# A change to a kernel

A Trainium2 kernel in Tile. Each change is traced through the code before it is run; then its result is given, and at the end why.

## The inputs

From the reference program:

~~~python
D_MODEL = 2048
BATCH = 1
SEQ = 256
DEPTH = 2
CHUNK = 64
Q_BLOCK = 128
N_MIXERS = 2
CONV_WIDTH = 31
N_HEADS = 16
QK_NOPE_DIM = 128
QK_ROPE_DIM = 64
V_HEAD_DIM = 128
Q_LORA_RANK = 512
KV_LORA_RANK = 512
D_FF = 4 * D_MODEL
ROPE_THETA = 10000.0
NORM_EPS = 1e-6
LN_EPS = 1e-5
N_CONV_LAYERS = (DEPTH + 1) // 2
N_MLA_LAYERS = DEPTH // 2
kernel_name = "hybrid_conformer_conv_mla_sqrelu_trunk"
_drawn_inputs = setup_inputs
def setup_inputs(seed: int = 0) -> dict:
    key = jax.random.key(seed)
    ks = iter(jax.random.split(key, 32))
    f32 = jnp.float32
    def dense(shape, fan_in):
        return jax.random.normal(next(ks), shape, f32) * (fan_in ** -0.5)
    def gain(shape):
        return 1.0 + 0.02 * jax.random.normal(next(ks), shape, f32)
    def bias(shape):
        return 0.02 * jax.random.normal(next(ks), shape, f32)
    Nc, Nm, D = N_CONV_LAYERS, N_MLA_LAYERS, D_MODEL
    x = jax.random.normal(next(ks), (BATCH, SEQ, D), f32)
    positions = jnp.broadcast_to(jnp.arange(SEQ, dtype=jnp.int32)[None, :], (BATCH, SEQ))
    return {
        "x": x,
        "positions": positions,
        "norm_mixer_g": gain((DEPTH, D)),
        "norm_mlp_g": gain((DEPTH, D)),
        "conv_w_pw1": dense((Nc, D, 2 * D), D),
        "conv_b_pw1": bias((Nc, 2 * D)),
        "conv_w_dw": dense((Nc, CONV_WIDTH, D), CONV_WIDTH),
        "conv_b_dw": bias((Nc, D)),
        "conv_ln_g": gain((Nc, D)),
        "conv_ln_b": bias((Nc, D)),
        "conv_w_pw2": dense((Nc, D, D), D),
        "conv_b_pw2": bias((Nc, D)),
        "mla_w_in": dense((Nm, D, Q_LORA_RANK + KV_LORA_RANK + QK_ROPE_DIM), D),
        "mla_q_norm_g": gain((Nm, Q_LORA_RANK)),
        "mla_kv_norm_g": gain((Nm, KV_LORA_RANK)),
        "mla_w_q_up": dense((Nm, Q_LORA_RANK, N_HEADS * (QK_NOPE_DIM + QK_ROPE_DIM)), Q_LORA_RANK),
        "mla_w_kv_up": dense((Nm, KV_LORA_RANK, N_HEADS * (QK_NOPE_DIM + V_HEAD_DIM)), KV_LORA_RANK),
        "mla_w_o": dense((Nm, N_HEADS * V_HEAD_DIM, D), N_HEADS * V_HEAD_DIM),
        "mlp_w1": dense((DEPTH, D, D_FF), D),
        "mlp_w2": dense((DEPTH, D_FF, D), D_FF),
        "final_norm_g": gain((D,)),
    }
def setup_inputs(seed=0):
    import zlib
    import numpy as np
    out = dict(_drawn_inputs(seed))
    spreads = {}
    factors = {'norm_mixer_g': 4.019,
     'conv_b_pw1': 4.105,
     'conv_ln_g': 3.94,
     'conv_ln_b': 4.626,
     'conv_b_pw2': 2.671,
     'mla_q_norm_g': 8.0,
     'mla_kv_norm_g': 8.0,
     'final_norm_g': 2.905}
    for name, (base, spread) in spreads.items():
        noise = np.random.default_rng([zlib.crc32(name.encode()), seed]).standard_normal(out[name].shape)
        drawn = base * np.exp(spread * noise) if base else spread * noise
        out[name] = __import__('jax').numpy.asarray(drawn.astype(out[name].dtype))
    for name, factor in factors.items():
        out[name] = (out[name] * factor).astype(out[name].dtype)
    return out
~~~

## The kernel

This version passes the check below. Parts that the changes do not touch are left out, as marked.

~~~python
import math
from contextlib import ExitStack
from fractions import Fraction
import concourse.bass as bass
import concourse.tile as tile
from concourse import mybir
from concourse._compat import with_exitstack
from concourse.masks import make_identity
F32 = mybir.dt.float32
F32R = mybir.dt.float32r
BF16 = mybir.dt.bfloat16
I32 = mybir.dt.int32
AF = mybir.ActivationFunctionType
ALU = mybir.AluOpType
AX = mybir.AxisListType
P = 128
D = 2048
KC = D // P
T = 2
S = T * P
FF = 4 * D
NB = 512
NNB = D // NB
W = 31
PAD = W - 1
H = 16
DN = 128
DR = 64
DV = 128
QR = 512
KR = 512
CHUNK = 64
PARTS = 4
PAD_CONST = 24
PAD_VECS = 16
PAD_SMALL = 8
PAD_RIGHT = 40
PAD_XT = 16
PAD_ASIDE = 16
PAD_KV = 48
PAD_STATS = 48
PAD_O = 16
WB = 6
LOOK = WB // 2 - 1
LAST_PE = 18
BUT_ONE_PE = 8
SIDE = 2
LAST_SIDE = (3, 6, 6)
JOIN = 14
LEAD = 7
# ... lines 51 to 57 stand in the diff
N_WARM = 14
N_WARM_LN = (4, 20, 6)
TOKENS_AT = 3
EPS = 1e-6
LN_EPS = 1e-5
SCALE = (DN + DR) ** -0.5
NEG = -1.0e30
TWO_PI = 2.0 * math.pi
def two_pi_parts(n, bits=6):
    rest = Fraction("6.283185307179586476925286766559005768394338798750")
    parts, lsb = [], Fraction(1, 8)
    for _ in range(n):
        q = (rest // lsb) * lsb
        parts.append(float(q))
        rest -= q
        lsb /= 1 << bits
    return parts
PI_PARTS = two_pi_parts(9)
@with_exitstack
def trunk_kernel(
    ctx: ExitStack,
    tc: tile.TileContext,
    x: bass.AP,
    positions: bass.AP,
    norm_mixer_g: bass.AP,
    norm_mlp_g: bass.AP,
    conv_w_pw1: bass.AP,
    conv_b_pw1: bass.AP,
    conv_w_dw: bass.AP,
    conv_b_dw: bass.AP,
    conv_ln_g: bass.AP,
    conv_ln_b: bass.AP,
    conv_w_pw2: bass.AP,
    conv_b_pw2: bass.AP,
    mla_w_in: bass.AP,
    mla_q_norm_g: bass.AP,
    mla_kv_norm_g: bass.AP,
    mla_w_q_up: bass.AP,
    mla_w_kv_up: bass.AP,
    mla_w_o: bass.AP,
    mlp_w1: bass.AP,
    mlp_w2: bass.AP,
    final_norm_g: bass.AP,
    inv_freq: bass.AP,
    out: bass.AP,
):
    nc = tc.nc
    PSUM = bass.MemoryType.PSUM
    const = ctx.enter_context(tc.tile_pool(name="const", bufs=1))
    main = ctx.enter_context(tc.tile_pool(name="main", bufs=1))
    wpool = ctx.enter_context(tc.tile_pool(name="wpool", bufs=2))
    small = ctx.enter_context(tc.tile_pool(name="small", bufs=1))
    psum, psum_cx = {}, [ExitStack()]
    def repool(name, **banks):
        psum_cx[0].close()
        psum_cx[0] = ExitStack()
        psum.clear()
        for kind, n in banks.items():
            psum[kind] = psum_cx[0].enter_context(tc.tile_pool(name=kind + name, bufs=n, space=PSUM, reuse_waits="tile"))
    ctx.callback(lambda: psum_cx[0].close())
    const.tile([P, PAD_CONST], F32, name="pad_const")
    small.tile([P, PAD_SMALL], F32, tag="pad_small", name="pad_small", bufs=1)
    edge = ctx.enter_context(tc.tile_pool(name="edge", bufs=1, side="right"))
    pad_right = edge.tile([P, PAD_RIGHT], F32, name="pad_right")
    nc.gpsimd.memset(pad_right, 0.0)
    uid = [0]
    def nm(s):
        uid[0] += 1
        return f"{s}_{uid[0]}"
    def acc_tile():
        return psum["acc"].tile([P, NB], F32, tag="acc", name=nm("acc"))
    def tr_tile():
        return psum["tr"].tile([P, NB], F32, tag="tr", name=nm("tr")) if "tr" in psum else acc_tile()
    def load(srcs, nj, pool=None):
        shape = [P, nj, sum(src.shape[-1] for src in srcs)]
        if pool is None:
            raw = wpool.tile(shape, F32, tag="raw", name=nm("raw"), bufs=3)
        else:
            raw = pool.tile(shape, F32, tag="more", name=nm("raw"), bufs=1)
        at = 0
# ... lines 138 to 141 left out
    def split_half(raw, h, eng):
# ... lines 143 to 146 left out
        nc.scalar.activation(hi, raw[:, js, :], AF.Copy)
# ... lines 148 to 166 left out
    def hi_part(ps, hi, scale=1.0):
        nc.scalar.activation(hi, ps, AF.Copy, scale=scale)
    def lo_part(ps, hi, lo, scale=None):
        if scale is None:
# ... lines 171 to 201 left out
    def to_T(src, k0, hi, lo, gain, pt=None):
        pt = pt if pt is not None else tr_tile()
# ... lines 204 to 261 left out
    xh = lambda k: xt[k // 4][:, k % 4, :S]
# ... lines 263 to 265 left out
    xh_kt = lambda k, t: xh(k)[:, t * P : (t + 1) * P]
    xl_kt = lambda k, t: xl(k)[:, t * P : (t + 1) * P]
    def residual_stage(last, gain, r_scale=None):
        ssq = small.tile([P, T, NNB], F32, tag="ssq", name=nm("ssq"), bufs=2) if last else None
        def add(n, ps, t):
            sl = slice(n * NB, (n + 1) * NB)
            if r_scale is None:
# ... lines 273 to 278 left out
        def prepare(n, only=None):
            sl = slice(n * NB, (n + 1) * NB)
            if last:
                if gain is not None:
                    for j in range(2):
                        to_T(xs, 4 * n + 2 * j, xh, xl, gain)
                for t in range(T) if only is None else [only]:
                    nc.scalar.activation(spare[-1](), xs[:, t, sl], AF.Square, accum_out=ssq[:, t, n : n + 1])
        return ssq, add, prepare
    def product_A(w, k_lo, nk, hi, lo, add, prepare, blocks=range(NNB), due=(), finish=None, before=None):
        due = list(due)
        for n in blocks:
            ps = [acc_tile() for _ in range(T)]
            n_end = 3 if finish is not None and n == blocks[-1] else 0
# ... lines 293 to 306 left out
                if u == 0 and n_end:
                    before()
            if n_end:
                for t in range(T):
                    for u in range(nk // 4 - n_end, nk // 4):
                        products(u, t)
                    add(n, ps, t)
                    prepare(n, t)
                    finish(t)
            else:
                for t in range(T):
                    add(n, ps, t)
                due.append(n)
        while due:
            prepare(due.pop(0))
    NPAIR = FF // P // PARTS // 2
    A11, A22, A12, S3, S1, S2, S4 = range(7)
    class Unit:
        def __init__(self, src, nj, chunks):
            self.src, self.nj, self.chunks = src, nj, chunks
    class Chunk:
        def __init__(self, prep, run, after=(), now=None, ahead=None):
            self.prep, self.run, self.after, self.now, self.ahead = prep, run, after, now, ahead
    def hi_lo(n):
        hi = wpool.tile([P, n, NB], F32R, tag="hi", name=nm("hi"), bufs=WB)
        lo = wpool.tile([P, n, NB], F32R, tag="lo", name=nm("lo"), bufs=WB)
        return [hi, lo]
    def split_into(parts, src):
        nc.scalar.activation(parts[0], src, AF.Copy)
        nc.vector.tensor_tensor(parts[1], src, parts[0].bitcast(F32), op=ALU.subtract)
    def stream(chunks, todo, blocked, pool):
        units = list(dict.fromkeys(unit for unit, _ in chunks))
        raws, parts, homes = {}, {}, {}
        def start(home):
            if len(raws) < len(units):
                unit = units[len(raws)]
                homes[unit] = home
                raws[unit] = load([unit.src], unit.nj, home)
        done = [0]
        def next_step():
            if todo and (todo[0] not in blocked or blocked[todo[0]]()):
                todo.pop(0)()
        def prep():
            n = done[0]
            if n == len(chunks):
                return
            done[0] += 1
            unit, c = chunks[n]
            unit.chunks[c].prep(raws[unit], parts.setdefault(unit, {}))
            if done[0] < len(chunks):
                unit, c = chunks[done[0]]
                if unit.chunks[c].ahead is not None:
                    unit.chunks[c].ahead(raws[unit])
                unit, c = chunks[n]
            if c == unit.last_read:
                start(homes[unit])
        for home in (None, None, None, pool):
            start(home)
        for n, (unit, c) in enumerate(chunks):
            chunk = unit.chunks[c]
            while done[0] < min(n + WB, len(chunks)):
                for _ in range(2 if len(todo) > 4 else 1):
                    next_step()
                prep()
            if done[0] == len(chunks):
                for fn in todo[: 2 if n < len(chunks) - 1 else None]:
                    todo.remove(fn)
                    fn()
            chunk.run(parts[unit])
            if chunk.now is not None:
                chunk.now()
            todo += chunk.after
        while todo:
            todo.pop(0)()
    def mlp(layer, ssq, next_gain, finish=None, before=None, last_w1=None):
        w1, w2 = mlp_w1[layer], mlp_w2[layer]
        r2 = small.tile([P, T], F32, tag="r2", name=nm("r2"), bufs=2)
        made_stage, pre, first_tiles, blocked, n_s, sums_left = [], [], {}, {}, [0], []
        def u_tile():
            return first_tiles.pop("u", None) or mp.tile([P, 2, S], F32, tag="U", name=nm("U"), bufs=N_U)
# ... lines 387 to 392 stand in the diff
                ps = []
                def chunk(h):
                    def prep(raw, parts):
                        parts[h] = [a.rearrange("p a (j n) -> p (a j) n", n=P) for a in hi_lo(2)]
                        split_into(parts[h], raw[:, 8 * h : 8 * h + 8, :])
                    def run(parts):
                        if not ps:
# ... lines 400 to 411 stand in the diff
                    def out():
                        if b == 0:
                            held["u"] = u_tile()
                        nc.scalar.activation(held["u"][:, b, :], ps[0], AF.Relu)
                    if h == 0:
                        return Chunk(prep, run)
                    return Chunk(prep, run, [square, forms, part] + extra if b == 1 else [], now=out)
                unit = Unit(rows(w1, 0, KC, ((q * NPAIR + p) * 2 + b) * P, P), KC, [chunk(h) for h in range(2)])
                unit.last_read = 1
                return unit
            def square():
                n_s[0] += 1
                v = held["u"]
                if p in sevens:
                    held["f"] = f = f_tile()
                    nc.scalar.activation(f[:, 0:4, :].rearrange("p (b t) n -> p b (t n)", b=2), v, AF.Square)
                    held["src"], shape = f[:, 1:8, :], [P, 7, P]
                else:
                    nc.scalar.activation(v, v, AF.Square)
                    held["src"], shape = v, [P, 2, S]
                held["hl"] = [mp.tile(shape, F32R, tag="s" + c, name=nm("s" + c), bufs=N_S) for c in "hl"]
            def forms():
                if p in sevens:
                    f = held["f"]
                    nc.vector.tensor_tensor(
                        f[:, 4:6, :], f[:, 0:1, :].broadcast_to([P, 2, P]), f[:, 1:3, :], op=ALU.subtract
                    )
                    nc.vector.tensor_tensor(f[:, 6, :], f[:, 1, :], f[:, 5, :], op=ALU.subtract)
                    nc.vector.tensor_tensor(f[:, 7, :], f[:, 3, :], f[:, 6, :], op=ALU.subtract)
            def part():
                hs[p] = held["hl"]
                split_into(hs[p], held["src"])
            blocked[square] = lambda: n_s[0] < N_S and not (p in sevens and sums_left)
            return [up_unit(b) for b in range(2)]
        def down_units(hs, q, n2, held, final):
            sevens = SEVENS[layer][q]
            last_seven = max(sevens)
            last_plain = max((p for p in range(NPAIR) if p not in sevens), default=None)
            last = q == PARTS - 1
            if last and not made_stage:
                made_stage.append(residual_stage(True, next_gain, r2))
            nssq, _, prepare = made_stage[0] if last else (None, None, None)
            na, nb = 2 * n2, 2 * n2 + 1
            ends = (1, nb), (1, na), (0, nb), (0, na)
            banks, seen = held
            outs = {(1, nb): "P2", (1, na): "Q3", (0, nb): "P4", (0, na): "Q0"}
            tail = last and n2 == NNB // 2 - 1 and finish is not None
            kept, kept_uv = [], []
            def xs_add(n, src, t):
                sl = slice(n * NB, (n + 1) * NB)
                nc.vector.scalar_tensor_tensor(
                    out=xs[:, t, sl], in0=src, scalar=r2[:, t : t + 1], in1=xs[:, t, sl], op0=ALU.mult, op1=ALU.add
                )
            def mm(name, sh, sl, mh, ml, stop):
                if name not in banks:
                    banks[name] = acc_tile()
                mm3(banks[name], sh, sl, mh, ml, name not in seen, stop)
                seen.add(name)
            def plain(p, k, part, n, t):
                gh, gl = (a[:, k, t * P : (t + 1) * P] for a in hs[p])
                bs = n - na
                mm(outs[t, n], gh, gl, part[0][:, bs, :], part[1][:, bs, :], (last or (t, n) == (0, na)) and p == last_plain and k == 1)
            def early():
                u, v = (kept_uv[0][:, i, :] for i in range(2))
                def first():
                    nc.vector.tensor_tensor(u, u, banks["Q6"], op=ALU.subtract)
                    nc.vector.tensor_tensor(v, u, banks["Q7"], op=ALU.subtract)
                def second():
                    xs_add(nb, banks["P1"], 1)
                    xs_add(nb, v, 0)
                def third():
                    nc.vector.tensor_tensor(u, banks["Q5"], u, op=ALU.subtract)
                    nc.vector.tensor_tensor(v, banks["Q5"], v, op=ALU.subtract)
                def fourth():
                    sums_left.clear()
                    xs_add(na, u, 1)
                    xs_add(na, v, 0)
                return [first, second, third, fourth]
            def end():
                if not last:
# ... lines 492 to 511 left out
            def plain_unit(p):
                def chunk(k):
# ... lines 514 to 525 left out
                    after = []
                    if p == NPAIR - 2 and last and n2 == NNB // 2 - 1:
                        after = [next_prepare]
                    if k == 1 and p == last_plain and not tail:
                        return Chunk(prep, run, now=end)
                    return Chunk(prep, run, after)
                return [chunk(k) for k in range(2)], 1
            def seven_unit(p):
                x, tt = [], []
                gh_gl = lambda f: (a[:, f, :] for a in hs[p])
                closing = final and p == last_seven
                def run(names):
                    def fn(parts):
                        for name, f, key, i in names:
                            part = parts[key]
                            mm(name, *gh_gl(f), part[0][:, i, :], part[1][:, i, :],
                               closing and (not last or name in ("P1", "Q5", "Q6", "Q7")))
                    return fn
                def close_one():
                    sums_left.append(n2)
                    kept_uv.append(mp.tile([P, 2, NB], F32, tag="W", name=nm("W"), bufs=1))
                    nc.scalar.activation(kept_uv[0][:, 0, :], banks["P1"], AF.Copy)
                def close_two():
                    for t, n in ((1, nb), (1, na)):
                        xs_add(n, banks[outs[t, n]], t)
                def close_four():
                    while todo and last:
                        todo.pop(0)()
                    first, *others = early()
                    if not last:
                        xs_add(nb, banks["P4"], 0)
                    todo[:0] = [first, *others]
                def leave():
                    n_s[0] -= 1
                def sums(raw):
                    x.append(raw.rearrange("p j (b n) -> p (j b) n", b=2))
                    tt.extend(mp.tile([P, 2, NB], F32, tag=c, name=nm(c), bufs=1) for c in ("T", "V"))
                    nc.vector.tensor_tensor(
                        tt[0], x[0][:, 0:1, :].broadcast_to([P, 2, NB]), x[0][:, 1:3, :], op=ALU.add
                    )
                def one(raw, parts):
                    parts["one"] = hi_lo(1)
                    split_into(parts["one"], x[0][:, 1:2, :])
                    nc.vector.tensor_tensor(tt[1][:, 0, :], tt[0][:, 0, :], x[0][:, 2, :], op=ALU.add)
                def two(raw, parts):
                    parts["two"] = hi_lo(2)
                    split_into(parts["two"], x[0][:, 2:4, :])
                    nc.vector.tensor_tensor(tt[1][:, 1, :], tt[1][:, 0, :], x[0][:, 3, :], op=ALU.add)
                def t13(raw, parts):
                    parts["t13"] = hi_lo(2)
                    split_into(parts["t13"], tt[0])
                def t24(raw, parts):
                    parts["t24"] = hi_lo(2)
                    split_into(parts["t24"], tt[1])
                return [
                    Chunk(one, run([("P1", A11, "one", 0)]), now=close_one if closing else None, ahead=sums),
                    Chunk(
                        two, run([("Q3", S4, "two", 0), ("P2", A12, "two", 1)]),
                        now=close_two if closing and not last else None,
                    ),
                    Chunk(t13, run([("Q5", S1, "t13", 0), ("Q7", S3, "t13", 1)])),
                    Chunk(
                        t24, run([("Q6", S2, "t24", 0), ("P4", A22, "t24", 1)]),
                        now=(close_four if closing else leave if not last and n2 == q % 2 else None),
                    ),
                ], 1
            made = []
            for p in range(NPAIR):
                chunks, last_read = seven_unit(p) if p in sevens else plain_unit(p)
                unit = Unit(rows(w2, 2 * (q * NPAIR + p), 2, na * NB, 2 * NB), 2, chunks)
                unit.last_read = last_read
                made.append(unit)
            return made
        with ExitStack() as cx:
            mp = cx.enter_context(tc.tile_pool(name=f"mp{layer}", bufs=1, reuse_waits="tile"))
            todo, chunks = [], []
            mp.tile([P, PAD_ASIDE], F32, name="pad_aside")
            aside = mp.tile([P, S], F32R, name="aside")
            mp.tile([P, 64 - PAD_ASIDE], F32, name="pad_aside2")
            spare.append(lambda: mp.tile([P, 2, NB], F32, tag="W", name=nm("W"), bufs=1)[:, 0, :])
            def norm():
                r = rms_rstd(ssq, NNB, D, "n")
                nc.vector.tensor_tensor(r2, r, r, op=ALU.mult)
            def put(unit, cs=None):
                chunks.extend((unit, c) for c in (range(len(unit.chunks)) if cs is None else cs))
            def ups(hs, q):
# ... lines 612 to 619 stand in the diff
            for q in range(PARTS):
                now, hs = hs, {}
                more = ups(hs, q + 1) if q < PARTS - 1 else []
                for n2 in ((0, 1) if q % 2 else (1, 0)):
                    final = q == PARTS - 1 or n2 == 1 - q % 2
                    units = down_units(now, q, n2, run, final)
                    sevens = [p for p in SEVENS[layer][q]]
                    plain = [p for p in range(NPAIR) if p not in sevens]
                    if more:
                        for c in ORDERS[not final]:
                            put(more.pop(0) if c == "T" else units[(sevens if c == "S" else plain).pop(0)])
                        if not final:
                            assert not more and not sevens and not plain
                    else:
                        for unit in units:
                            put(unit)
# ... lines 636 to 642 stand in the diff
    with ExitStack() as cx:
        cv = cx.enter_context(tc.tile_pool(name="cv", bufs=1, reuse_waits="tile"))
        cv2 = cx.enter_context(tc.tile_pool(name="cv2", bufs=2, reuse_waits="tile"))
        squares_to = cv.tile([P, NB], F32, name="squares_to")
        spare.append(lambda: squares_to)
        vecs_cv = cv.tile([P, n_vecs - 4 * KC], F32, name="vecs_cv")
        vecs2_cv = cv.tile([P, 2 * KC], F32, name="vecs2_cv")
        b_pw1 = vecs_cv[:, 0 : 2 * KC]
        b_dw = vecs_cv[:, 2 * KC : 3 * KC]
        ln_g = vecs2_cv[:, 0:KC]
        ln_b = vecs2_cv[:, KC : 2 * KC]
        g_q = vecs2[:, 0 : QR // P]
        g_kv = vecs2[:, QR // P :]
        NW = W * KC // 4
        w_dw = cv.tile([P, W * KC], F32, name="w_dw")
        vecs_rows = stage_rows(cv, vec_rows, nc.scalar)
        xn = cv.tile([P, T, D], F32, tag="tok", name="xn")
        b2 = cv.tile([P, D], F32, name="b2")
        cn = cv.tile([P, T, D], F32, tag="tok", name="cn")
        sh = cv.tile([P, KC, S], F32R, name="sh")
        sl_ = cv.tile([P, KC, S], F32R, name="sl_")
        cv.tile([P, PAD_STATS], F32, name="pad_stats")
        stats = cv.tile([P, T, KC // 2, 6], F32, name="stats")
        UC = 2
        NU = UC * KC
        raws, wjs = {}, {}
        def conv_load(n):
            if n < NU:
                c, k = n // UC, n % UC * 8
                raws[n] = load(
                    [rows(conv_w_pw1[0], k, 8, c * P, P), rows(conv_w_pw1[0], k, 8, D + c * P, P)], 8
                )
            elif n < NU + KC // 2:
                raws[n] = load([rows(conv_w_pw2[0], 2 * (n - NU), 2, 0, 2 * NB)], 2)
        def conv_half(n, h):
            if n < NU + KC // 2:
                wjs[n, h] = split_half(raws[n], h, nc.gpsimd if 0 < n + h and (n, h) < (NU + 1, 1) else nc.vector)
        def conv_split(n):
            conv_half(n, 0)
            conv_half(n, 1)
        def conv_w(n, j):
            half = raws[n].shape[1] // 2
            hi, lo = wjs[n, j // half]
            return hi[:, j % half, :], lo[:, j % half, :]
        def conv_mm(c, k0, nk=4):
            for k in range(k0, k0 + nk):
                wh, wl = conv_w(UC * c + k // 8, k % 8)
                for b in range(2):
                    bs = slice(b * P, (b + 1) * P)
                    o = pss[c][b][:, :S]
                    nc.tensor.matmul(o, wh[:, bs], xh(k), start=k == 0, stop=False)
                    nc.tensor.matmul(o, wh[:, bs], xl(k), start=False, stop=False)
                    nc.tensor.matmul(o, wl[:, bs], xh(k), start=False, stop=k == KC - 1)
        pss, ubs, pcs, cas, cts, sides, left = {}, {}, {}, {}, {}, {}, {}
        rest = lambda c: LAST_REST[c - KC + 3] if c > KC - 4 else REST[min(c, 2)]
        n_side = lambda c: LAST_SIDE[c - KC + 3] if c > KC - 4 else SIDE
        tap = lambda c, w: w_dw[:, w * KC + c : w * KC + c + 1]
        def sum_tile():
            return psum["sum"].tile([P, NB], F32, tag="sum", name=nm("sum"))
        def ca_part(c):
            if c // 2 not in cas:
                cas[c // 2] = cv2.tile([P, 2 * S], F32, tag="ca", name=nm("ca"))
            return cas[c // 2][:, c % 2 * S : (c % 2 + 1) * S]
        def glu(c):
            ub = ubs[c] = cv2.tile([P, PAD + S], F32, tag="ub", name=nm("ub"), bufs=3)
            (nc.vector if c == KC - 1 else nc.gpsimd).memset(ub[:, 0:PAD], 0.0)
            sg = cv2.tile([P, S], F32, tag="sg", name=nm("sg"), bufs=1)
            va, ga = pss.pop(c)
            nc.scalar.activation(sg, ga[:, :S], AF.Sigmoid, bias=b_pw1[:, KC + c : KC + c + 1])
            if c == KC - 1:
                nc.vector.scalar_tensor_tensor(
                    out=ub[:, PAD:], in0=va[:, :S], scalar=b_pw1[:, c : c + 1], in1=sg, op0=ALU.add, op1=ALU.mult
                )
            else:
                vb = cv2.tile([P, S], F32, tag="vb", name=nm("vb"), bufs=1)
                nc.scalar.activation(vb, va[:, :S], AF.Identity, bias=b_pw1[:, c : c + 1])
                nc.gpsimd.tensor_tensor(ub[:, PAD:], vb, sg, op=ALU.mult)
        def product(c, w):
            pr = cv2.tile([P, S], F32, tag="tp", name=nm("tp"), bufs=sum(LAST_SIDE))
            nc.scalar.activation(pr, ubs[c][:, w : w + S], AF.Copy, scale=tap(c, w))
            return pr
        def diag(c, w):
# ... lines 725 to 729 left out
            nc.scalar.activation(dg, ident, AF.Copy, scale=tap(c, w))
# ... lines 731 to 770 left out
        def dve_tap(c):
            w = left[c].pop(0)
            out = pcs[c]
            if w is None:
# ... lines 775 to 794 left out
        def dve_taps(c, fill):
            n, last = 0, turns.get("last")
            lead = 0 if c in (0, KC - 1) else LEAD
            while sum(len(v) for v in left.values()) > rest(c):
# ... lines 799 to 804 left out
                if fill and (k is None or n >= FILL_AT[c == KC - 1]):
                    fill.pop(0)()
                if k is None:
# ... lines 808 to 831 left out
        def ln_stats(c):
            fill = []
            if c % 2 == 1:
# ... lines 835 to 839 left out
                fill.append(lambda: nc.scalar.activation(
                    cn[:, :, (c - 1) * P : (c + 1) * P], ct.rearrange("p (t n) -> p t n", t=T), AF.Copy
# ... lines 842 to 853 left out
        with tc.manual_schedule():
# ... lines 855 to 859 left out
            for h in range(2):
                hs = slice(h * D // 2, (h + 1) * D // 2)
                nc.scalar.activation(xn[:, 1, hs], xs[:, 1, hs], AF.Square, accum_out=xsq[:, h : h + 1])
# ... lines 863 to 879 left out
            def turn0(n):
                for j in range(2):
                    pt = acc_tile() if n == 2 else sum_tile() if n == 1 or j == 1 else None
                    to_T(xn, 4 * n + 2 * j, xh, xl, g_mix[0], pt)
# ... lines 884 to 966 left out
            def ln_swish(jj):
# ... lines 968 to 975 left out
                for ks in ((0, 1), (1, 2)) if jj == 0 else ((0, 2),):
# ... lines 977 to 982 left out
                    nc.scalar.activation(sh[:, ks, :], sp[:, js, :], AF.Copy)
# ... lines 984 to 992 left out
            for m in range(NP):
# ... lines 994 to 997 left out
                for j in range(2):
# ... lines 999 to 1001 left out
                    wh, wl = conv_w(NU + m, j)
                    for b in range(2):
                        bs = slice(b * NB, (b + 1) * NB)
                        for t in range(T):
                            mm3(ps2[b][t], sh_kt(k, t), sl_kt(k, t), wh[:, bs], wl[:, bs], k == 0, k == KC - 1)
# ... lines 1007 to 1020 left out
    with tc.tile_pool(name="rt", bufs=1, reuse_waits="tile") as rt:
# ... lines 1022 to 1035 left out
        def turns(dst, src, unit):
            nc.vector.tensor_scalar(
                dst, src, scalar1=1.0 / (TWO_PI * unit), scalar2=MAGIC, op0=ALU.mult, op1=ALU.add
            )
            nc.vector.tensor_scalar(dst, dst, scalar1=MAGIC, scalar2=unit, op0=ALU.subtract, op1=ALU.mult)
# ... lines 1041 to 1071 left out
    with ExitStack() as cx:
# ... lines 1073 to 1087 left out
        HG = 4
# ... lines 1089 to 1094 left out
        def unit(key, srcs, shape):
            pieces[key] = len(units)
            units.append((srcs, shape))
        for u in range(KC // 2):
            unit(("kv", u), [rows(mla_w_in[0], 2 * u, 2, QR, 2 * NKV)], [P, 2, 2 * NKV])
        for u in range(KC // 4):
            unit(("q", u), [rows(mla_w_in[0], 4 * u, 4, 0, QR)], [P, 4, QR])
        def kv_unit(g, i):
            unit(("kvu", g, i), [rows(mla_w_kv_up[0], 0, NJ, (g * HG + 2 * i) * (DN + DV), 2 * (DN + DV))],
                 [P, NJ, 2 * (DN + DV)])
        def q_units(g):
            hs = slice(g * HG, (g + 1) * HG)
            qn = ("qn", g), [wq4[:, j : j + 1, hs, :DN] for j in range(NJ)], [P, NJ, HG * DN]
            qp = ("qp", g), [wq4[:, j : j + 1, hs, DN:] for j in range(NJ)], [P, NJ, HG * DR]
            for u in (qn, qp) if g == 1 else (qp, qn):
                unit(*u)
# ... lines 1111 to 1119 left out
        for m in range(H // 2):
            unit(("o", m), [rows(mla_w_o[0], 2 * m, 2, 0, 2 * NB)], [P, 2, 2 * NB])
# ... lines 1122 to 1165 left out
        nc.scalar.activation(kpB[DR:, :], mk[DR:, :], AF.Copy)
        for i in range(2):
            for j in range(HG):
                nc.scalar.activation(qpB[i][DR:, j, :], mq[DR:, :], AF.Copy)
# ... lines 1170 to 1192 left out
        def kv_piece(g, i, c):
# ... lines 1194 to 1200 left out
            if c < 2:
                o = po[:, :S]
                ns = slice(c * (DN + DV), c * (DN + DV) + DN)
                for j in range(NJ):
                    wh, wl = w_at(key, j)
                    nc.tensor.matmul(o, wh[:, ns], kvh[:, j, :], start=j == 0, stop=False)
                    nc.tensor.matmul(o, wh[:, ns], kvl[:, j, :], start=False, stop=False)
                    nc.tensor.matmul(o, wl[:, ns], kvh[:, j, :], start=False, stop=j == NJ - 1)
                in_parts(o, kTs[g], 2 * i + c)
            else:
# ... lines 1211 to 1213 left out
                for j in range(NJ):
                    wh, wl = (a.rearrange("p (h n) -> p h n", h=2)[:, :, DN:] for a in w_at(key, j))
                    mm3(o, kvh[:, j, ts], kvl[:, j, ts], wh, wl, j == 0, j == NJ - 1)
                nc.vector.tensor_copy(vvs[g][:, t, 2 * i * DV : 2 * (i + 1) * DV], po[:, : 2 * DV])
        def qn_piece(g, i):
# ... lines 1219 to 1225 left out
            for j in range(NJ):
                wh, wl = w_at(key, j)
                nc.tensor.matmul(o, wh[:, ns], qh[:, j, :], start=j == 0, stop=False)
                nc.tensor.matmul(o, wh[:, ns], ql[:, j, :], start=False, stop=False)
                nc.tensor.matmul(o, wl[:, ns], qh[:, j, :], start=False, stop=j == NJ - 1)
            in_parts(o, qTs[g], i)
        def qp_piece(g, t):
# ... lines 1233 to 1236 left out
            for j in range(NJ):
                wh, wl = w_at(key, j)
                mm3(o, qh[:, j, ts], ql[:, j, ts], wh, wl, j == 0, j == NJ - 1)
            qr = scratch[:, t * HG * DR : (t + 1) * HG * DR].rearrange("p (h n) -> p h n", h=HG)
            nc.scalar.activation(qr, o.rearrange("p (h n) -> p h n", h=HG), AF.Copy)
# ... lines 1242 to 1257 left out
        def qp_turn(g, m):
# ... lines 1259 to 1268 left out
            hs = slice(2 * m, 2 * m + 2)
            o = pt.rearrange("p (i n) -> p i n", i=2)
            nc.scalar.activation(qpAs[g][:, hs, :], o, AF.Copy)
            nc.scalar.activation(qpB[g % 2][:DR, hs, :], o[:DR], AF.Copy)
# ... lines 1273 to 1310 left out
        def weights_turn(h):
# ... lines 1312 to 1316 left out
            nc.scalar.activation(pT, pt[:, : 3 * P], AF.Copy)
# ... lines 1318 to 1329 left out
        def o_piece(k):
# ... lines 1331 to 1334 left out
            wh, wl = w_at(("o", m), j)
            for b in range(2):
                bs = slice(b * NB, (b + 1) * NB)
                for t in range(T):
                    mm3(ps_o[b][t], oh_kt(k, t), ol_kt(k, t), wh[:, bs], wl[:, bs], k == 0, k == H - 1)
        with tc.manual_schedule():
# ... lines 1341 to 1348 left out
            for k in range(KC):
# ... lines 1350 to 1356 left out
                wh, wl = w_at(("kv", u), j)
                for t in range(T):
                    for i in range(2):
                        ns = slice(i * NKV, (i + 1) * NKV)
                        mm3(ps[t][i][:, :NKV], xh_kt(k, t), xl_kt(k, t), wh[:, ns], wl[:, ns], k == 0, k == KC - 1)
            for t in range(T):
                for i in range(2):
                    nc.scalar.activation(
                        ckv[:, t, i * NKV : (i + 1) * NKV], ps[t][i][:, :NKV], AF.Copy, scale=r[:, t : t + 1]
                    )
            ps = [acc_tile() for _ in range(T)]
            for k in range(KC):
# ... lines 1369 to 1372 left out
                wh, wl = w_at(("q", u), j)
                for t in range(T):
                    mm3(ps[t], xh_kt(k, t), xl_kt(k, t), wh, wl, k == 0, k == KC - 1)
# ... lines 1376 to 1392 left out
                if k == 13:
# ... lines 1394 to 1397 left out
                    nc.scalar.activation(kpA, pt[:, :S], AF.Copy)
                    nc.scalar.activation(kpB[:DR, :], pt[:DR, S:], AF.Copy)
            cq = at.tile([P, T, QR], F32, tag="cx", name="cq")
            for t in range(T):
                nc.scalar.activation(cq[:, t, :], ps[t], AF.Copy, scale=r[:, t : t + 1])
# ... lines 1403 to 1474 left out
    def finish(ssq, t):
# ... lines 1476 to 1490 left out
        for n in range(NNB):
# ... lines 1492 to 1496 left out
            else:
                nc.scalar.activation(ob, ob, AF.Copy, scale=y)
# ... lines 1499 to 1530 left out
~~~

## The check

Each version is built for the chip and then run in the instruction-level simulator with its race detector on. The run must end, and the outputs must be finite and agree with the reference within bounds. A version can fail by a data race, a semaphore race, a deadlock, NaN or inf, wrong values, a read of memory that it has not written, or a refusal by the build. The simulator fills memory that was never written with NaN and refuses most reads of bytes that still belong to an earlier tile. Tile gives a tile its slot at its first write; tiles of one tag take their slots in the order in which the code first writes them, while other ready work may be reordered; a deadlock over slots is found when the kernel is built.

## Change 1, to the kernel above

~~~diff
--- before.py
+++ after.py
@@ -51,7 +51,7 @@
 REST = (16, 18, 22)
 LAST_REST = (20, 16, 0)
 FILL_AT = (5, 15)
-ORDERS = "ST" * 8, "TS" * 8
+ORDERS = "TS" * 8, "TS" * 8
 N_S, N_U = 10, 4
 SEVENS = tuple((tuple(range(8)),) * 3 + (last,) for last in ((0, 2, 4), (0, 2)))
 MADE = tuple((range(8),) * 3 + (last,) for last in ((0, 2, 1, 3, 4, 5, 6, 7),) * 2)
@@ -387,6 +387,7 @@
         def f_tile():
             return first_tiles.pop("f", None) or mp.tile([P, 8, P], F32, tag="W", name=nm("W"), bufs=1)
         def up_units(hs, q, p, extra):
+            follows = q > 0
             sevens = SEVENS[layer][q]
             held = {}
             def up_unit(b):
@@ -400,12 +401,12 @@
                             ps.append(acc_tile()[:, :S])
                         wh, wl = parts.pop(h)
                         o = ps[0]
-                        xh_k = lambda k: xh(k) if k or (q, p, b) == (0, MADE[layer][0][0], 0) else aside
+                        xh_k = lambda k: aside if k == 0 and follows else xh(k)
                         for low in (h, 1 - h):
                             for j in range(8):
                                 k = 8 * h + j
                                 if low:
-                                    nc.tensor.matmul(o, wl[:, j, :], xh_k(k), start=False, stop=False)
+                                    nc.tensor.matmul(o, wl[:, j, :], xh(k), start=False, stop=False)
                                 else:
                                     nc.tensor.matmul(o, wh[:, j, :], xh_k(k), start=k == 0, stop=False)
                                     nc.tensor.matmul(o, wh[:, j, :], xl(k), start=False, stop=k == KC - 1)
@@ -612,8 +613,14 @@
                 end = norm if q == 0 else last_w1 if q == PARTS - 1 else None
                 return [
                     unit for p in MADE[layer][q]
-                    for unit in up_units(hs, q, p, [end] if p == MADE[layer][q][-1] and end is not None else [])
+                    for unit in up_units(
+                        hs, q, p,
+                        [end] if p == MADE[layer][q][-1] and end is not None
+                        else [second_copy] if (q, p) == (0, MADE[layer][0][1]) else [],
+                    )
                 ]
+            def second_copy():
+                nc.scalar.activation(aside, xh(0).bitcast(F32), AF.Copy)
             hs, run = {}, ({}, set())
             for unit in ups(hs, 0):
                 put(unit)
@@ -636,7 +643,6 @@
                     if final:
                         run = ({}, set())
             with tc.manual_schedule():
-                nc.scalar.activation(aside, xh(0).bitcast(F32), AF.Copy)
                 first_tiles.update(u=u_tile(), f=f_tile())
                 stream(chunks, todo, blocked, mp)
             return made_stage[0][0], [lambda fn=fn, n=n: fn(n) for fn, n in pre]
~~~

### Trace

1. Hunks in order.
 - `ORDERS[0]` goes from `"ST" * 8` to `"TS" * 8`. This is the interleave of up units (T) and down units (S) in the half where `final` is true. It touches tags `U`, `W`, `sh`, `sl`, `hi`, `lo`, `raw`, `T`, `V` and the `acc` banks.
 - `follows = q > 0` is a new Python flag.
 - `xh_k` returns `aside` for k == 0 only when `follows`, otherwise `xh(k)`. The `wl` matmul now always reads `xh(k)`.
 - `ups` attaches `[second_copy]` to pair `MADE[layer][0][1]` of part 0. `second_copy` is the ScalarE copy of `xh(0)` into `aside`.
 - The same copy is removed from the head of the manual schedule.

2. Is `ORDERS` still consistent in count? `ups` gives 8 pairs times 2 = 16 units. For q = 0 the halves are n2 = 1 (`final`, since 1 - 0 = 1) and n2 = 0 (not final). Index `not final` takes `ORDERS[0]`, then `ORDERS[1]`, each with 8 T and 8 S. So `more` goes 16, 8, 0, and `sevens` is emptied in each half, as all of q = 0..2 are `range(8)`. The assert holds.

3. Who writes `aside` before its first read? Readers are the `wh` matmuls with k = 0 and q ≥ 1. The first stands in T1 of the part-1 units, after all 16 units of part 0. `second_copy` enters `todo` after chunk h = 1 of pair 1, b = 1, that is chunk 7 of 32. `todo` then holds `square, forms, part, second_copy`. `blocked[square]` needs `n_s[0] < 10`, here 1, and an empty `sums_left`. Each later chunk pops at least one entry, so the copy is issued by about chunk 11. The read comes at chunk 32 or later in program order, and the copy-to-PE dependence is one between tile accesses. This closes at `[second_copy] if (q, p) == (0, MADE[layer][0][1])`.

4. Name and list checks. `def second_copy()` stands before `for unit in ups(hs, 0)`, so the name is bound. `MADE[layer][0]` is `range(8)`, so `[1]` is 1. The conditional chain gives `[end]` to p = 7 and `[second_copy]` to p = 1, so `norm` is not lost. It is added only where `b == 1`, hence once per layer.

5. Part 0 now reads `xh(0)` for every k = 0 product. These bytes are already read by the first pair in the earlier version, and `xh(1)`, in the same `xt[0]` tile, is read in every unit. Could something rewrite `xh(0)` while `wl` of parts 1 to 3 still reads it? The visible writer is `to_T(xs, ..., xh, xl, gain)` inside `prepare`, made through `made_stage`, which is created only when `last`, q = 3. All part-3 up units are put during q = 2. Lines 492 to 511 are left out, but any writer of `xh(0)` there would be ordered against the reads of `xh(0)` just the same. The values agree too: `aside` is an ACT Copy of fp32r data, with the same operand dtype and shape [128, 256].

6. Accumulation flags: for h = 0, low = 0 comes first, so `wh` with k == 0 has `start=True` before any `wl`. For h = 1, low = 1 comes first, and `stop` falls on k = 15 of the `xl` product, issued last. Unchanged.

7. Slots of `sh`/`sl` (10): at the start of a final half the old part holds 8 once p7's square is popped. Pairs 0 and 1 of the next part take `n_s` to 10, and pair 2's square blocks. `leave` runs only when `n2 == q % 2`, the second half. S1' brings 9, and so on: 8 leaves and 6 squares end at 8. T moving ahead of S in the final half alters no `leave`.

8. Slots of `U` (4), written at once in `out` at b = 0. Can a fifth be written before the first is squared on ScalarE? Pairs 2 and 3 are blocked with their U at T5 and T7. T9 writes p4: three held. S1' then leaves and pair 2's square goes. T11 writes p5: at most four held. S2' stands before T11, and the second half is still T9 S1' T10 S2' as before. At the part boundary the order is T16 S8' T1 S1. p7's three entries are popped in the four chunks of S8', so p0's U finds a slot. For q = 2 making part 3 (order 0, 2, 1, 3, ...), 1 and 3 are blocked at T9 with 4: three again, and T13 comes after the `part` of 1.

9. Tag `W` has one slot, shared by `f`, `kept_uv` and the `spare` tile of `prepare`. T8 now stands directly before S8, whose chunk "one" runs `close_one`. If a `square` were popped there with its `part` pending, the copy from `banks["P1"]` would wait on ScalarE for a later ScalarE read of `f`: a deadlock. Is it popped? T8 puts pair 3's entries behind pair 2's blocked `square`, with `n_s` = 10, and no leave occurs in this half. The last `f` is pair 1's, done since about T5. Closed by `blocked[square] = lambda: n_s[0] < N_S ...`. After `close_one`, `sums_left` also blocks sevens until `fourth`.

10. The closing sums had T8 and T9 before S1' earlier; now only T9. At S8's t24, `close_four` puts four entries before the six waiting ones: length 10. Before each of T9's two chunks two steps run (`2 if len(todo) > 4`, 10 then 8), so `first`, `second`, then `third`, `fourth` are issued before T9's second chunk. S1' opens a new `P1` after that. T9 itself needs one bank: T8's `ps` was read by its Relu, P2 and Q3 by `close_two`, P4 by `close_four`. The `acc` bank count is not printed, but the peak is still seven accumulators plus one `ps`. No bank waits for a read issued later.

11. Streaming tags: `hi`/`lo` take one pair per chunk. Chunk n + 5 takes the slot of n - 1, which has run. `T` of the next S is written by `ahead`, and `V` by its preps `one` and `two`, after the t24 prep of the S before it. A T unit between only widens this. `raw` follows the list of units, four deep, and both kinds have `last_read` = 1, so `raws[unit]` exists at each `ahead`.

12. Removing the copy from the head leaves `first_tiles.update(...)` first, and nothing needed the copy's result except the `aside` reads. `aside` is still declared in the same place, so the sizes of `mp` are unchanged. Its first write is still on ScalarE, an engine that may read and write SBUF.

13. Weighing: the riskiest access is the PE's read of `aside` in part 1, closed by `second_copy` being queued at pair 1 of part 0 and never blocked. The next is `close_one` on tag `W` directly after T8, closed by `n_s` standing at 10. No fault was found; some doubt stays with the lines left out. The forecast is a pass.

Verdict before the run: it passes the check (chance of passing: 88 in 100).

### Result

The version passed the check. It also gave the right result on a Trainium2 chip.

## Why change 1 passed

A near version read memory that it had not written, or went out of bounds:

~~~text
RuntimeError: Attempt to read data for sbuf tensor aside_3879 (id: 416) accessed memory that's potentially conflicting with
  - fr_3835 (line 1029, id: 408)
  - an_3837 (line 1031, id: 409)
  - k1_3840 (line 1036, id: 410)
  - k2_3841 (line 1037, id: 411)
  - an2_3842 (line 1038, id: 412)
~~~

From that version to this one:

~~~diff
--- before.py
+++ after.py
@@ -608,15 +608,18 @@
                 r = rms_rstd(ssq, NNB, D, "n")
                 nc.vector.tensor_tensor(r2, r, r, op=ALU.mult)
-            def before_sevens():
-                norm()
-                nc.scalar.activation(aside, xh(0).bitcast(F32), AF.Copy)
             def put(unit, cs=None):
                 chunks.extend((unit, c) for c in (range(len(unit.chunks)) if cs is None else cs))
             def ups(hs, q):
-                end = before_sevens if q == 0 else last_w1 if q == PARTS - 1 else None
+                end = norm if q == 0 else last_w1 if q == PARTS - 1 else None
                 return [
                     unit for p in MADE[layer][q]
-                    for unit in up_units(hs, q, p, [end] if p == MADE[layer][q][-1] and end is not None else [])
+                    for unit in up_units(
+                        hs, q, p,
+                        [end] if p == MADE[layer][q][-1] and end is not None
+                        else [second_copy] if (q, p) == (0, MADE[layer][0][1]) else [],
+                    )
                 ]
+            def second_copy():
+                nc.scalar.activation(aside, xh(0).bitcast(F32), AF.Copy)
             hs, run = {}, ({}, set())
             for unit in ups(hs, 0):
~~~

The easiest break is the first read of `aside`. `xh_k = lambda k: aside if k == 0 and follows else xh(k)` makes part 1 the first reader, and `"TS" * 8` puts its first up unit at chunk 32, counted from 0, right after part 0's chunks 0 to 31. The read is in that first chunk.

What keeps it right is `else [second_copy] if (q, p) == (0, MADE[layer][0][1]) else []`. Chunk 7 queues `square`, `forms`, `part`, `second_copy`. Chunks 8 to 11 each pop one before their run, so the copy is issued before chunk 11's products, 21 chunks ahead of the read.

The near version put the copy in `before_sevens`, queued after chunk 31 behind `square`, `forms` and `part`. Four entries are not `> 4`, so one step, `square`, runs before chunk 32. The matmul is then traced before any write of `aside`, and no dependence on the later copy can help it. The message names a read of `aside_3879` over bytes of `fr_3835`, `an_3837` and others. It names no instruction; this first `wh` matmul is the likely one.

The rule comes from the check and the message: for most reads, bytes need a write under the tile's own name before the read. The popping order comes from `stream`.

The trace in hindsight. The forecast was right. Step 3 decided it: copy queued at chunk 7, issued by chunk 11, first read at chunk 32, all confirmed on recount. Step 3 stopped at this placement and did not show where the choice ends: the same copy queued after chunk 31 fails. Step 5 rested partly on left-out lines, and step 10 on an unprinted `acc` bank count; the passing build and run settle both for this version. The orderings of steps 8 and 9 for `U` and `W` are likewise borne out, since the build found no slot deadlock. The chip's right result is separate evidence for the chip.

To carry over. When an initial copy moves into a deferred work queue, count how many entries are popped before the first reader's chunk, and recount when the order of units changes too.
